# A change to a kernel

A Trainium2 kernel in raw Bass. Each change is traced through the code before it is run; then its result is given, and at the end why.

## The inputs

From the reference program:

~~~python
D_MODEL = 1024
BATCH = 1
SEQ = 512
DEPTH = 2
CHUNK = 64
N_META = 16
N_A_LAYERS = DEPTH // 2
N_B_LAYERS = DEPTH - N_A_LAYERS
S5_GROUP = 16
S5_GROUPS = D_MODEL // S5_GROUP
S5_STATE = 64
S5_MIN_STEP = 1e-3
S5_MAX_STEP = 1e-1
N_HEADS = 16
N_KV_HEADS = 4
HEAD_DIM = 64
GQ = N_HEADS // N_KV_HEADS
WINDOW = 128
WINDOW_CHUNKS = WINDOW // CHUNK
FFN_DIM = 2816
CONV_WIDTH = 3
RMS_EPS = 1e-6
NEG_INF = -1e30
kernel_name = 'yoco_s5_swa_sink_convffn_meta'
_drawn_inputs = setup_inputs
def setup_inputs(seed: int = 0) -> dict:
    key = jax.random.key(seed)
    ks = jax.random.split(key, 24)
    nrm = jax.random.normal
    f32 = jnp.float32
    D, F, G, P, Hc = D_MODEL, FFN_DIM, S5_GROUPS, S5_STATE, S5_GROUP
    qd, kvd = N_HEADS * HEAD_DIM, 2 * N_KV_HEADS * HEAD_DIM
    n_idx = jnp.arange(P, dtype=f32)
    return {
        'x': nrm(ks[0], (BATCH, SEQ, D), f32),
        'meta': nrm(ks[1], (N_META, D), f32),
        's5_norm': 1.0 + 0.02 * nrm(ks[2], (N_A_LAYERS, D), f32),
        's5_lambda_re': -0.5 + 0.01 * nrm(ks[3], (N_A_LAYERS, G, P), f32),
        's5_lambda_im': math.pi * n_idx + 0.01 * nrm(ks[4], (N_A_LAYERS, G, P), f32),
        's5_log_step': jax.random.uniform(ks[5], (N_A_LAYERS, G), f32, math.log(S5_MIN_STEP), math.log(S5_MAX_STEP)),
        's5_b_re': nrm(ks[6], (N_A_LAYERS, G, P, Hc), f32) * (2 * Hc) ** -0.5,
        's5_b_im': nrm(ks[7], (N_A_LAYERS, G, P, Hc), f32) * (2 * Hc) ** -0.5,
        's5_c_re': nrm(ks[8], (N_A_LAYERS, G, Hc, P), f32) * (2 * P) ** -0.5,
        's5_c_im': nrm(ks[9], (N_A_LAYERS, G, Hc, P), f32) * (2 * P) ** -0.5,
        's5_d': nrm(ks[10], (N_A_LAYERS, D), f32),
        's5_w_glu': nrm(ks[11], (N_A_LAYERS, D, 2 * D), f32) * D ** -0.5,
        'kv_norm': 1.0 + 0.02 * nrm(ks[12], (D,), f32),
        'w_kv': nrm(ks[13], (D, kvd), f32) * D ** -0.5,
        'attn_norm': 1.0 + 0.02 * nrm(ks[14], (N_B_LAYERS, D), f32),
        'w_q': nrm(ks[15], (N_B_LAYERS, D, qd), f32) * D ** -0.5,
        'sinks': 0.5 * nrm(ks[16], (N_B_LAYERS, N_HEADS), f32),
        'w_o': nrm(ks[17], (N_B_LAYERS, qd, D), f32) * qd ** -0.5,
        'ffn_norm': 1.0 + 0.02 * nrm(ks[18], (DEPTH, D), f32),
        'ffn_w_up': nrm(ks[19], (DEPTH, D, 2 * F), f32) * D ** -0.5,
        'ffn_conv': nrm(ks[20], (DEPTH, CONV_WIDTH, 2 * F), f32) * CONV_WIDTH ** -0.5,
        'ffn_w_down': nrm(ks[21], (DEPTH, F, D), f32) * F ** -0.5,
        'final_norm': 1.0 + 0.02 * nrm(ks[22], (D,), f32),
    }
def setup_inputs(seed=0):
    import zlib
    import numpy as np
    out = dict(_drawn_inputs(seed))
    spreads = {}
    factors = {'s5_norm': 5.671,
     's5_lambda_re': 8.0,
     's5_b_re': 2.898,
     's5_b_im': 2.92,
     's5_c_re': 2.888,
     's5_c_im': 2.876,
     'kv_norm': 8.0,
     'attn_norm': 8.0,
     'sinks': 4.288,
     'ffn_norm': 2.784,
     'final_norm': 2.825}
    for name, (base, spread) in spreads.items():
        noise = np.random.default_rng([zlib.crc32(name.encode()), seed]).standard_normal(out[name].shape)
        drawn = base * np.exp(spread * noise) if base else spread * noise
        out[name] = __import__('jax').numpy.asarray(drawn.astype(out[name].dtype))
    for name, factor in factors.items():
        out[name] = (out[name] * factor).astype(out[name].dtype)
    return out
~~~

## The kernel

This version passes the check below. Parts that the changes do not touch are left out, as marked.

~~~python
from contextlib import ExitStack
import numpy as np
import concourse.bass as bass
from concourse import mybir
F32 = mybir.dt.float32
F32R = mybir.dt.float32r
I32 = mybir.dt.int32
ACT = mybir.ActivationFunctionType
ALU = mybir.AluOpType
AX = mybir.AxisListType
P = 128
D = 1024
SEQ = 512
META = 16
L = SEQ + META
HALF = L // 2
KD = D // P
FFN = 2816
KF = FFN // P
EPS = 1e-6
G, S, HC = 64, 64, 16
T = 8
NC = L // T
# ... lines 24 to 30 stand in the diff
CH = 64
NCH = SEQ // CH
NQ = NCH + 1
BAND = 2 * CH
KEYS = BAND + META
HD = 64
HEADS = 16
KVH = 4
HP = HEADS // 2
CONV = 3
LIVE = (META - (CONV - 1)) // 4 * 4
# ... lines 42 to 55 left out
W_AT = (0, 6, 12, 17)
S_GLU = 0
S_UP0 = S_GLU + 4 * KD
S_DN0 = S_UP0 + 4 * KF
# ... lines 60 to 63 left out
S_DN1 = S_UP1 + 4 * KF
# ... lines 65 to 88 left out
def trunk(nc, x, meta, s5_norm, s5_lambda_re, s5_lambda_im, s5_log_step, s5_b_re, s5_b_im, s5_c_re, s5_c_im,
          s5_d, s5_w_glu, kv_norm, w_kv, attn_norm, w_q, sinks, w_o, ffn_norm, ffn_w_up, ffn_conv, ffn_w_down,
          final_norm, out, k_scratch, v_scratch):
    first = (nc.sbuf_base + 31) // 32 * 8
    last = nc.sbuf_usable_end // 4
    def at(name, col, cols, dtype=F32):
        assert first + col + cols <= last, name
        return nc.alloc_sbuf_tensor_at(name, [P, cols], dtype, offset=4 * (first + col))
# ... lines 97 to 104 left out
    W_RAW, W_SPL = KF * P, 2 * KF * P
    Z_K = 0
    Z_H = Z_K + 632
    Z_RAW = Z_H + KD * L
    Z_SPL = Z_RAW + W_RAW
# ... lines 110 to 117 left out
    conv_w = z.put("conv_w", 2 * 3 * 2 * KF)
# ... lines 119 to 167 left out
    phase = zc.put("phase", PAIRS * 3 * NV)[:].rearrange("p (q r c) -> p q r c", q=PAIRS, r=3)
    after = lambda r: phase[:, :, r, MID_C + 1:NV]
    before = lambda r: phase[:, :, r, 0:MID_C][:, :, ::-1]
    zprod = zc.put("zprod", 8 * NV)[:].rearrange("p (r q c) -> p r q c", r=2, q=4)
    lpow = [zc.put(f"lpow{r}", PAIRS * (T + 1))[:].rearrange("p (k q) -> p k q", k=T + 1) for r in range(2)]
    coef = [zc.put(f"coef{r}", PAIRS) for r in range(2)]
    rho = zc.put("rho", PAIRS)
# ... lines 175 to 177 left out
    ssq5 = zc.put("ssq5", T)
    rst5 = zc.put("rst5", T)
    dgain = zc.put("dgain", KD)
    cg = [t[:].rearrange("p (q h) -> p q h", q=PAIRS)
          for t in (at("cg0", Z_ZST + 1024, 512), at("cg1", Z_C + PAIRS * 3 * NV, 512))]
    zp = Zone(Z_C, PAIRS * 3 * NV)
    pm = {n: zp.put("pm_" + n, PAIRS) for n in ("lr", "li", "step", "ar", "th", "v", "n", "f", "q", "m", "a", "b",
# ... lines 185 to 187 left out
    zp = Zone(Z_C + 1024, PAIRS * 3 * NV - 1024)
# ... lines 189 to 191 left out
    g5row = zp.put("g5row", PAIRS * HC)
    pick = zp.put("pick", P)
    zh = Zone(Z_H, KD * L)
    rhot = zh.put("rhot", PAIRS * NV)[:].rearrange("p (q c) -> p q c", q=PAIRS)
    win_t = at("win_t", Z_H + 4 * L, 2 * 2 * 4 * TH)[:].rearrange("p (b r q t h) -> p b r q t h", b=2, r=2, q=4, t=T)
    gy = x_raw.rearrange("p k (n x c) -> p k n x c", n=4, x=2)
    zh = Zone(Z_H, KD * L)
    brow = [zh.put(f"brow{r}", P * HC)[:].rearrange("p (s h) -> p s h", h=HC) for r in range(2)]
    grow = at("grow", Z_SPL + W_RAW + 2048, P)
    crow = at("crow", Z_SPL + W_RAW + 2048 + P, 3 * P)
    sinkrow = at("sinkrow", Z_SPL + W_RAW + 2048 + 4 * P, HEADS)
    pads = lambda zone: [zone + (W_AT[n] + KC) * P for n in range(2)]
    kern = [at(f"kern{n}", pads(Z_SPL)[n], 2 * TH - HC) for n in range(2)]
    same = at("same", pads(Z_SPL)[0] + 2 * TH - HC, HC)
    skip = at("skip", pads(Z_RAW)[0], KD * HC)[:].rearrange("p (k h) -> p k h", k=KD)
# ... lines 207 to 216 stand in the diff
    acc = zc.put("acc", L)
    sq = tiles(zc.put("sq", 2 * L), 2)
    cbuf = tiles(zc.put("cbuf", 2 * L), 2)
    sig = tiles(zc.put("sig", 2 * L), 2)
# ... lines 221 to 229 left out
    zb = Zone(Z_A, 2 * KF * L)
# ... lines 231 to 253 left out
    with ctx:
        sem = lambda name: ctx.enter_context(nc.semaphore(name))
# ... lines 256 to 264 left out
        consts_set, par_in, rows_in, crow_in, b_in, c_in, g5_in, xt_in = (
            sem(n) for n in ("consts_set", "par_in", "rows_in", "crow_in", "b_in", "c_in", "g5_in", "xt_in"))
        x_in = [sem(f"x_in{n}") for n in range(2)]
        first_full, first_copied = sem("first_full"), sem("first_copied")
        PAR_FULL, GAIN_FULL, C_FULL, ROWS_FULL, B_FULL, CONV_FULL, U_FULL = range(1, 8)
        C_COPIED, ROWS_COPIED, CONV_COPIED, U_COPIED = 2, 3, 4, 5
        angles_ready, sincos_ready, lpow_ready, args_ready, turns_ready, ssq5_ready, rst5_ready, xn_ready = (
            sem(n) for n in ("angles_ready", "sincos_ready", "lpow_ready", "args_ready", "turns_ready", "ssq5_ready",
                             "rst5_ready", "xn_ready"))
        bbar_ready, bpad_zero, bpad_ready, rhot_ready = (
            sem(n) for n in ("bbar_ready", "bpad_zero", "bpad_ready", "rhot_ready"))
# ... lines 276 to 307 left out
                             "scaled_dve", "written"))
        block = ctx.enter_context(nc.Block())
        flat = lambda n: slot[n][:, :, :].rearrange("p a n -> p (a n)")
        PAR = [slot[2][:, 1, n * PAIRS:(n + 1) * PAIRS] for n in range(3)]
# ... lines 312 to 318 stand in the diff
        bank_of, at_bank = {}, 0
        for name in banks:
            if name[0] == "y" and name[-1] == "a" and at_bank % 2:
                at_bank += 1
# ... lines 323 to 328 left out
        v_of = lambda b: flat(b % 2)[:, V_COL:V_COL + 8 * NV]
        own = [slot[3][:, n, :] for n in range(2)]
        def bank_wait(eng, name):
            eng.wait_ge(bank_full, fill_of[name])
        def bank_gone(eng, name):
# ... lines 334 to 336 left out
            elif name[0] == "g":
# ... lines 338 to 340 left out
        def kernel_rows(eng, b):
            for t in range(T):
                src = kern_scratch[b].rearrange("g h c -> h g c")
                eng.dma_start(toep[t * HC:(t + 1) * HC, 8 * b:8 * (b + 1), :],
                              src[:, :, (T - 1 - t) * HC:(2 * T - 1 - t) * HC]).then_inc(toep_in[b], 16)
        def gelu_rows(eng, k, groups):
            for g in groups:
                eng.dma_start(x_raw[g * HC:(g + 1) * HC, k, :].rearrange("h (t c) -> h t c", t=T),
                              gelu_scratch[k].rearrange("(t h) g c -> g h t c", t=T)[g]).then_inc(gy_in[k % 4], 16)
        @block.sync
        def _(sp):
            dma = sp.dma_start
            dma(lrow[0:PAIRS, :], s5_lambda_re[0].rearrange("(q t) s -> q (t s)", t=2)).then_inc(par_in, 16)
            dma(irow[0:PAIRS, :], s5_lambda_im[0].rearrange("(q t) s -> q (t s)", t=2)).then_inc(par_in, 16)
            dma(lst[0:PAIRS, :], s5_log_step[0].rearrange("(q t) -> q t", t=2)).then_inc(par_in, 16)
            for r, c in enumerate((s5_c_re, s5_c_im)):
# ... lines 357 to 368 stand in the diff
                ).then_inc(crow_in, 16)
            dma(sinkrow[:, :], sinks[0].partition_broadcast(P)).then_inc(crow_in, 16)
            def load(buf, src, nk, split):
                if split is not None:
                    sp.wait_ge(hi_done, split)
                    sp.wait_ge(lo_done, split)
                dma(buffer_of(raw_all, buf, nk).rearrange("p (k c) -> p k c", k=nk), src).then_inc(raw_landed[buf], 16)
            def half(w, n, col):
                return w[:, n * KC:(n + 1) * KC, bass.ds(col, P)]
            for n in range(4):
                load(n, half(glu_v, n % 2, n // 2 * D), KC, None)
            def kernel_in(b):
                sp.wait_ge(kern_out[b % 2], 16 * (b // 2 + 1))
                kernel_rows(sp, b)
            def gelu_in(k):
                sp.wait_ge(gy_out[k % 4], 16 * (k // 4 + 1))
                gelu_rows(sp, k, range(SP_ROWS))
# ... lines 386 to 406 stand in the diff
                    for n in range(4):
                        split = sp.snap(i * 4 + (base + n - 3))
                        load(n, half(w, n % 2, cols[n // 2]), KC, split)
            def down(w, base):
                with sp.Fori(0, KD) as i:
                    col = sp.snap(i * P)
                    for n in range(4):
                        split = sp.snap(i * 4 + (base + n - 3))
                        load(n, w[:, W_AT[n]:W_AT[n] + DN[n], bass.ds(col, P)], DN[n], split)
            def one_stream(w, tiles, base):
                with sp.Fori(0, tiles // 2) as i:
                    cols = [sp.snap(i * (2 * P) + n * P) for n in range(2)]
                    for n in range(4):
                        split = sp.snap(i * 4 + (base + n - 3))
                        load(n, half(w, n % 2, cols[n // 2]), KC, split)
            two_streams(glu_v, 1, KD, D, S_GLU)
            two_streams(up_v[0], 0, KF, FFN, S_UP0)
            down(dn_v[0], S_DN0)
            one_stream(kv_v, 4, S_KV)
            for n in range(4):
                load(n, half(q_v, n % 2, n // 2 * P), KC, S_Q + n - 3)
            for a in range(2):
                sp.wait_ge(kv_evicted, a + 1)
                dma(k_scratch[2 * a:2 * a + 2].rearrange("t d n -> (t d) n"), kvt[:, a, :]).then_inc(k_written, 16)
            def k_load(j, scored):
                kj = k_scratch[bass.ds(j, 1)].rearrange("a d n -> (a d) n") if not isinstance(j, int) else k_scratch[j]
                if scored is not None:
                    sp.wait_ge(scores_done, scored)
                for half in range(2):
                    rows = slice(half * CH, (half + 1) * CH)
# ... lines 437 to 440 left out
                    dma(kcur[rows, :, BAND:KEYS],
                        kj[:, None, 0:META].to_broadcast([HD, NQ, META])).then_inc(k_in, 16)
            def v_load(j64, used):
                if used is not None:
                    sp.wait_ge(pv_done, used)
# ... lines 446 to 450 left out
            sp.wait_ge(k_written, 32)
            sp.wait_ge(slab_used, S_Q)
            k_load(0, None)
            sp.wait_ge(v_copied, 2)
            dma(v_scratch[META:L, :].rearrange("(n p) c -> p n c", p=P), vtok[:, 0:4, :]).then_inc(v_written, 16)
            dma(v_scratch[0:META, :], vtok[0:META, 4, :]).then_inc(v_written, 16)
            sp.wait_ge(v_written, 32)
            sp.wait_ge(pads_zero, 1)
# ... lines 459 to 471 left out
            for n in range(4):
                sp.wait_ge((scaled_act, scaled_dve)[n % 2], n // 2 + 1)
                dma(out[0, n * P:(n + 1) * P, :], otok[:, n, :]).then_inc(written, 16)
            sp.wait_ge(written, 64)
        @block.scalar
        def _(act):
            chain = Chain(act, act_chain)
            run = nc.scalar.activation
            def split(s, buf, landed, nk):
                act.wait_ge(raw_landed[buf], landed)
                act.wait_ge(slab_used, s - (NB - 1))
                run(buffer_of(w_hi_all, buf, nk), buffer_of(raw_all, buf, nk), ACT.Copy).then_inc(hi_done, 1)
            def split_at(base, m, q, nk):
                buf = q % NB
                first = base + q
                if isinstance(m, int):
                    split(first + 4 * m, buf, 4 * (first + 4 * m - buf) + 16, nk)
                else:
                    split(m * 4 + first, buf, m * 16 + (4 * (first - buf) + 16), nk)
# ... lines 491 to 493 left out
            def gelu_in(k):
                act.wait_ge(gy_out[k % 4], 16 * (k // 4 + 1))
                gelu_rows(act, k, range(SP_ROWS, 8))
            def kernel_out(b):
                act.wait_ge(kern_ready, b + 1)
                act.dma_start(kern_scratch[b].rearrange("g h c -> (g h) c"), kern[b % 2][:, :]
                              ).then_inc(kern_out[b % 2], 16)
            act.dma_start(g5row[0:2, :].rearrange("p (q h) -> p q h", h=HC),
                          s5_norm[0].rearrange("(q t h) -> t q h", t=2, h=HC)).then_inc(g5_in, 16)
# ... lines 503 to 506 left out
            chain.link(run(pm["c"][:, :], pm["a"][:, :], ACT.Sin, scale=0.5))
            chain.link(run(pm["c"][:, :], pm["c"][:, :], ACT.Square))
            run(pm["c"][:, :], pm["c"][:, :], ACT.Copy, scale=-2.0, bias=1.0).then_inc(sincos_ready, 1)
            def output_factors():
                act.wait_ge(first_full, C_FULL)
                for r in range(2):
                    run(cpow[r][:, :, 0, :], slot[1][:, r, :].rearrange("p (q h) -> p q h", q=PAIRS), ACT.Copy,
                        scale=(1.0, -1.0)[r]).then_inc(first_copied, 1)
                act.wait_ge(first_full, ROWS_FULL)
# ... lines 516 to 525 stand in the diff
                if t == T // 2:
                    act.wait_ge(x_in[1], 32)
                if t >= 2:
                    chain.wait(chain.value() - 1)
                chain.did(run(junk[0:NC, (t % 2) * D:(t % 2 + 1) * D], xc[0:NC, t * D:(t + 1) * D], ACT.Square,
                              accum_out=ssq5[0:NC, t:t + 1]))
            def input_copy(b):
                act.wait_ge(first_full, U_FULL + b)
                run(u5[:, 8 * b:8 * (b + 1), :].rearrange("p (a g) c -> p a (g c)", a=2),
                    slot[b % 2][:, :, 0:4 * NC], ACT.Copy).then_inc(first_copied, 1)
            def input_map(b):
                for r in range(2):
                    name = f"w{b}{'ab'[r]}"
                    bank_wait(act, name)
                    run(win[b][:, r].rearrange("p q s -> p (q s)"), in_bank(name), ACT.Copy).then_inc(win_copied, 1)
            def kernels(b):
                if b == 0:
                    act.wait_ge(consts_set, 4)
                if b >= 2:
                    act.wait_ge(kern_out[b % 2], 16 * (b // 2))
# ... lines 546 to 559 stand in the diff
                    act.wait_ge(args_ready, 1)
                    run(after(1), after(2), ACT.Sin, scale=-TURN)
                    chain.link(run(after(0), after(2), ACT.Sin, scale=0.5 * TURN))
# ... lines 563 to 574 stand in the diff
                ins = run(gy[:, k].rearrange("p n x c -> p x n c"),
                          slot[2][:, :, 0:4 * NC].rearrange("p x (n c) -> p x n c", n=4), ACT.Gelu_apprx_tanh)
                ins.then_inc(gy_ready, 1)
                gelu_out(k)
            def glu_operand(k):
                act.wait_ge(gy_in[k % 4], 16 * 8 * (k // 4 + 1))
                act.wait_ge(v_full, 5 + (k * L + L - 1) // (8 * P) if k < 7 else 8)
                run(xg_hi[:, k, :], x_raw[:, k, :], ACT.Copy).then_inc(glu_x_hi, 1)
            def stream(k):
                act.wait_ge(h_full, k + 1)
                run(h[:, k, 0:META + 2 * P], slot[2 + k % 2][:, 0, 0:META + 2 * P], ACT.Copy)
                run(h[:, k, META + 2 * P:L], slot[2 + k % 2][:, 1, 0:2 * P], ACT.Copy).then_inc(h_copied[k % 2], 1)
            act.wait_ge(consts_set, 1)
            for t in range(T // 2):
                squares(t)
            output_factors()
            for t in range(T // 2, T):
# ... lines 592 to 640 stand in the diff
                        if n == 2:
                            act.wait_ge(win_pool, 8 - POOL_MAPS)
                            act.wait_ge(win_dve, POOL_MAPS)
                        run(buffer_of(w_hi_all, n, KC), buffer_of(raw_all, n, KC), ACT.Copy).then_inc(hi_done, 1)
                if b >= 1:
                    gelu_in(b - 1)
                if b >= 3:
                    glu_operand(b - 3)
            gelu_in(7)
# ... lines 650 to 653 left out
            def residual(p, m, par, g):
# ... lines 655 to 658 left out
                if g is not None:
                    mi = m if isinstance(m, int) else act.snap(m)
                    run(tile_of(xa_hi, mi), tile_of(h, mi), ACT.Copy, scale=column(gain(g), mi)
                        ).then_inc(x_hi_done[p], 1)
            def rms(p):
                act.wait_ge(stat_full[p], 1)
                run(halves(rinv[:, :]), acc_of(3), ACT.Sqrt, scale=1.0 / D, bias=eps[:, :]).then_inc(stat_read[p], 1)
# ... lines 666 to 685 left out
            def up(p, l, base, before, nxt):
                real = (0, META)[l]
                def tap(q, m):
# ... lines 689 to 692 left out
                    run(cbuf[:, q, real:L], ubuf_of(q)[:, 2 + real:L + 2], ACT.Copy, scale=w).then_inc(tap_done[p], 1)
# ... lines 694 to 697 left out
                def act_copy(m):
                    act.wait_ge(act_done[p], m + 1)
                    run(tile_of(act_hi, m, real), abuf[:, real:L], ACT.Copy).then_inc(act_hi_done[p], 1)
# ... lines 701 to 745 left out
            def out_copy(m, par):
                act.wait_ge(ot_full, m + 1)
                o = otok[:, :, m * P:(m + 1) * P] if isinstance(m, int) else otok[:, :, bass.ds(act.snap(m * P), P)]
                run(o, slot[2 + par][:, 0, :].rearrange("p (n c) -> p n c", n=4), ACT.Copy).then_inc(ot_copied, 1)
            def attention():
                rms("dn0")
                for k in range(KD):
                    if k % 2 == 0:
                        split_at(S_KV, 0, 4 + k // 2, KC)
                    run(xq_hi[:, k, :], h[:, k, :], ACT.Copy, scale=gain(G_ATT)[:, k:k + 1]).then_inc(xq_hi_done, 1)
# ... lines 756 to 758 left out
                run(vtok[:, 0:4, :].rearrange("p n (a c) -> p a n c", a=2),
                    slot[2][:, :, :].rearrange("p a (n c) -> p a n c", n=4), ACT.Copy).then_inc(v_copied, 1)
                run(vtok[0:META, 4, :], slot[3][0:META, 0, 0:2 * P], ACT.Copy).then_inc(v_copied, 1)
                def heads(j, hp, par):
# ... lines 763 to 775 left out
                    run(tile_of(ao_hi, hp, 0, META), slot[3][:, 0, 0:META], ACT.Copy).then_inc(ao_hi_done, 1)
# ... lines 777 to 800 left out
            run(rinv[:, 0:4], slot[3][:, 1, 0:4], ACT.Sqrt, scale=1.0 / D, bias=eps[:, :]).then_inc(fin_rms, 1)
            act.wait_ge(fin_rinv, 1)
            for n in (0, 2):
                run(otok[:, n, :], otok[:, n, :], ACT.Copy, scale=rinv[:, n:n + 1]).then_inc(scaled_act, 1)
        @block.tensor
        def _(pe):
# ... lines 807 to 818 left out
            ins.then_inc(first_full, 1)
            pe.wait_ge(g5_in, 16)
            mm(slot[2][:, 0, :], pick[0:2, :], g5row[0:2, :], start=True, stop=True).then_inc(first_full, 1)
# ... lines 822 to 829 left out
            ins.then_inc(first_full, 1)
            pe.wait_ge(rows_in, 16 * 7)
            pe.wait_ge(angles_ready, 1)
            tr(ROWS[:, 0:7 * KD], grow[0:7 * KD, :], ident[0:7 * KD, 0:7 * KD]).then_inc(first_full, 1)
# ... lines 834 to 838 left out
            ins.then_inc(first_full, 1)
            pe.wait_ge(crow_in, 32)
            pe.wait_ge(first_copied, ROWS_COPIED)
# ... lines 842 to 844 left out
            ins.then_inc(first_full, 1)
            def inputs(b):
                if b == 0:
                    pe.wait_ge(xn_ready, T)
                pe.wait_ge(first_copied, U_COPIED + b - 2 if b >= 2 else C_COPIED)
# ... lines 850 to 852 left out
                ins.then_inc(first_full, 1)
            def input_map(b):
                pe.wait_ge(*((win_dve, b + 1) if b < POOL_MAPS else (win_pool, b + 1 - POOL_MAPS)))
                if b == 0:
                    pe.wait_ge(first_copied, CONV_COPIED)
                for r in range(2):
                    ps = begin_bank(f"w{b}{'ab'[r]}")
                    for q in range(4):
                        ins = tr(ps[:, q * P:(q + 1) * P], win_t[:, b % 2, r, q].rearrange("p t h -> p (t h)"),
                                 ident[:, :])
                    ins.then_inc(bank_full, 1)
            def additions(b):
                for x in "ab":
                    bank_gone(pe, f"w{b}{x}")
                if b < 2:
                    pe.wait_ge(first_copied, U_COPIED + 7)
                else:
                    pe.wait_ge(z_ready, b - 1)
                for q in range(4):
                    for r in range(2):
                        for t in range(2):
                            col = V_COL + (r * 4 + q) * NV
                            ins = mm(flat(b % 2)[t * S:(t + 1) * S, col:col + NV],
                                     win[b][:, r, q, t * S:(t + 1) * S],
                                     u5[:, 2 * (4 * b + q) + t, 0:NV], start=True, stop=True)
                ins.then_inc(v_full, 1)
            def kernels(b):
                pe.wait_ge(skip_ready, 1)
                pe.wait_ge(bpad_ready, 1)
                pe.wait_ge(cpow_ready, b + 1)
                ps = begin_bank(f"g{b}")
                rows = lambda n: slice(n * 2 * HC, (n + 1) * 2 * HC)
                for r in range(2):
                    for n in range(4):
                        mm(ps[rows(n), 0:TH], bpad[r][:, 4 * b + n].rearrange("p g h -> p (g h)"),
                           cpow[r][:, 4 * b + n, 0:T, :].rearrange("p k h -> p (k h)"), start=r == 0, stop=False)
                for n in range(4):
                    ins = mm(ps[rows(n), 0:HC], ident[:, rows(n)], skip[:, b, :], start=False, stop=True)
                ins.then_inc(bank_full, 1)
            def outputs(k):
# ... lines 893 to 895 left out
                for n in range(4):
                    o = lambda x, rows: ps[x][rows, n * NC:(n + 1) * NC]
                    for x in range(2):
                        g = 8 * k + 2 * n + x
                        for rows in (slice(0, S), slice(S, P)):
                            mm(o(x, rows), toep[:, g, rows], u5[:, g, :], start=True, stop=False)
                    for r in range(2):
                        for x in range(2):
                            part = slice(x * S, (x + 1) * S)
                            w = cpow[r][part, 4 * k + n, 1:T + 1, :].rearrange("p k h -> p (k h)")
                            for rows in (slice(0, S), slice(S, P)):
                                ins = mm(o(x, rows), w[:, rows], zst[part, k % 3, r, n, :], start=False, stop=r == 1)
                            if n == 3 and r == 1:
                                ins.then_inc(bank_full, 1)
            def stream(k):
                ps = slot[2 + k % 2]
                if k == 0:
                    for x in "ab":
                        bank_gone(pe, f"y7{x}")
                elif k == 1:
                    pe.wait_ge(z_ready, 8)
                else:
                    pe.wait_ge(h_copied[k % 2], k // 2)
                tr(ps[:, 0, 0:META], xt_meta[0:META, k * P:(k + 1) * P], ident[0:META, 0:META])
                for n in range(4):
# ... lines 921 to 964 stand in the diff
                nk = sum(chunks)
                start, stop = part or (0, nk)
                k = 0
                for c, tiles_in_c in enumerate(chunks):
                    for kc in range(tiles_in_c):
                        if start <= k < stop:
# ... lines 971 to 976 left out
                            for n, (w, xx) in enumerate(((hi, x_hi), (hi, x_lo), (lo, x_hi))):
                                for half, (a, b) in enumerate(tokens):
                                    ins = mm(slot[dst][:, half, 0:b - a], w, xx[:, k, a:b],
# ... lines 980 to 988 left out
            def statistics(p):
                pe.wait_ge(acc_done[p], KD)
                for half in range(2):
                    ins = mm(slot[3][:, half, 0:HALF], ones[:, :], acc[:, half * HALF:(half + 1) * HALF],
# ... lines 993 to 997 left out
            def glu_pair(m, e):
                def column(q, part=None, used=(1, 1)):
                    slab(m * 4 + (S_GLU + 2 * q), (KC, KC), 2 * q, 2 * e + q, xg_hi, xg_lo,
                         ready=glu_ready if isinstance(m, int) and m == 0 and q == 0 else None, part=part, used=used)
# ... lines 1002 to 1039 left out
            def down(p, base, before, tokens, hook=None):
                def act_ready(k):
                    if k == 0 or k >= W_AT[3]:
                        pe.wait_ge(act_hi_done[before], max(k + 1, W_AT[3]))
                        pe.wait_ge(act_lo_done[before], max(k + 1, W_AT[3]))
                def tile(m, e):
                    if isinstance(m, int) and m < 2:
                        pe.wait_ge(up_evicted[before], 2 * KF - 1 + e)
# ... lines 1048 to 1058 left out
            def attention():
# ... lines 1060 to 1089 left out
                def heads(j, hp, e, ahead):
# ... lines 1091 to 1110 left out
                    def product(t):
                        pe.wait_ge(pt_copied, hp * GRP + (t + 1))
                        for n in range(GRP):
                            blk = GRP * t + n
                            for half in range(2):
                                part = slice(half * HD, (half + 1) * HD)
# ... lines 1117 to 1146 left out
                def o_tile(m, e):
# ... lines 1148 to 1154 left out
                    slab(m * 2 + S_O, (KC, KC), 2 * e, e, ao_hi, ao_lo, tokens=LIVE_TOKENS,
                         part=(HP - 1, HP) if isinstance(m, int) and m == 0 else None)
# ... lines 1157 to 1165 left out
            def out_tile(m, e):
                pe.wait_ge(hg_done, m + 1)
                if isinstance(m, int) and m < 2:
                    pe.wait_ge(act_hi_done["up1"], KF)
# ... lines 1170 to 1189 left out
        def _(dve):
# ... lines 1191 to 1227 left out
            dve.wait_ge(first_full, PAR_FULL)
# ... lines 1229 to 1232 left out
            link(tt(a["th"], a["li"], a["step"], ALU.mult))
# ... lines 1234 to 1239 left out
            for part in (PI2_B, PI2_C):
                stt(a["a"], a["n"], -part, a["a"], ALU.mult, ALU.add)
                link(stt(turn8[:, :], a["m"], -part / 8, turn8[:, :], ALU.mult, ALU.add))
            ts(a["a"], a["a"], -PI_IN, PI_IN, ALU.max, ALU.min).then_inc(angles_ready, 1)
            exp_small(a["mag"], a["ar"], a["v"], a["n"], a["f"], a["q"], pi[:, :])
            tt(rho[:, :], a["mag"], a["mag"], ALU.mult)
            tt(a["d"], a["lr"], a["lr"], ALU.mult)
            link(tt(a["th"], a["li"], a["li"], ALU.mult))
            tt(rho[:, :], rho[:, :], rho[:, :], ALU.mult)
# ... lines 1249 to 1254 left out
            for n in (1, 2, 4):
                cmul([lpow[r][:, n + 1:2 * n + 1, :] for r in range(2)], [lpow[r][:, 1:n + 1, :] for r in range(2)],
                     [lpow[r][:, n:n + 1, :].to_broadcast([P, n, PAIRS]) for r in range(2)], ltmp_of(n))
            ts(turn8[:, :], turn8[:, :], float(1 / (2 * np.pi)), None, ALU.mult)
            tt(rho[:, :], rho[:, :], rho[:, :], ALU.mult).then_inc(lpow_ready, 1)
            nc.vector.reciprocal(a["d"], a["d"])
# ... lines 1261 to 1268 left out
            link(tt(coef[1][:, :], a["ci"], a["d"], ALU.mult))
            dve.wait_ge(first_full, GAIN_FULL)
            for r in range(2):
                ins = tt(cg[r], coef[r][:, :, None].to_broadcast([P, PAIRS, HC]), GAIN, ALU.mult)
# ... lines 1273 to 1280 stand in the diff
            link(nc.vector.memset(rhot[:, :, 0:1], 0.0))
            for r in range(2):
# ... lines 1283 to 1288 stand in the diff
                        chunk8[:, None, :].to_broadcast([P, PAIRS, MID_C]), ALU.mult))
                link(ts(after(1), after(2), MAGIC, None, ALU.add))
                stt(after(2), after(1), MAGIC, after(2), ALU.subtract, ALU.subtract).then_inc(args_ready, 1)
                nc.vector.memset(phase[:, :, 0, MID_C], 1.0)
                nc.vector.memset(phase[:, :, 1:3, MID_C], 0.0)
            def in_map(b):
                if b >= 2:
                    bank_wait(dve, f"w{b - 2}b")
                lp = [own[0][:, r * T * PAIRS:(r + 1) * T * PAIRS].rearrange("p (k q) -> p k q", k=T)
                      [:, T - 1::-1, 4 * b:4 * b + 4].rearrange("p t q -> p q t")[:, :, :, None]
                      .to_broadcast([P, 4, T, HC]) for r in range(2)]
                bb = [bbar[r][:, 4 * b:4 * b + 4, None, :].to_broadcast([P, 4, T, HC]) for r in range(2)]
# ... lines 1301 to 1303 left out
                tt(o[1], lp[0], bb[1], ALU.mult)
                link(tt(tmp, lp[1], bb[1], ALU.mult))
                link(tt(o[0], o[0], tmp, ALU.subtract))
                link(tt(tmp, lp[1], bb[0], ALU.mult))
# ... lines 1308 to 1316 stand in the diff
                q4 = slice(4 * b, 4 * b + 4)
                shaped = lambda t: t.rearrange("p (r q c) -> p r q c", r=2, q=4)
                v, o = shaped(v_of(b)), shaped(flat(3)[:, 0:8 * NV])
                cos = phase[:, q4, 0, :][:, None].to_broadcast([P, 2, 4, NV])
                sines = lambda planes: phase[:, q4, planes, :].rearrange("p q r c -> p r q c")
                tt(zprod, v, cos, ALU.mult)
                link(tt(o, v[:, ::-1], sines(slice(1, 3)), ALU.mult))
                link(tt(v, zprod, o, ALU.add))
                for r in range(2):
                    ins = nc.vector.tensor_tensor_scan(
                        flat(3)[:, r * 4 * NV:(r + 1) * 4 * NV], rhot[:, q4, :].rearrange("p q c -> p (q c)"),
                        v_of(b)[:, r * 4 * NV:(r + 1) * 4 * NV], 0.0, ALU.mult, ALU.add)
                link(ins)
                tt(zprod, o, cos, ALU.mult)
                link(tt(v, o[:, ::-1], sines(slice(2, 0, -1)), ALU.mult))
                if b >= 3:
                    bank_wait(dve, f"y{b - 3}b")
                tt(zst[:, b % 3, :, :, 1:NC], zprod, v, ALU.add).then_inc(z_ready, 1)
# ... lines 1335 to 1351 left out
            def update(p, m, e, g, last_slab):
                dve.wait_ge(slab_used, last_slab)
                first, product = {"dn0": (0, acc_of), "o": (LIVE, live_of), "dn1": (META, real_of)}[p]
                hm = halves(tile_of(h, m, first))
# ... lines 1356 to 1360 left out
            def inverse_rms(p, scaled=False):
                dve.wait_ge(stat_read[p], 1)
                nc.vector.reciprocal(rinv[:, :], rinv[:, :]).then_inc(rinv_ready[p], 1)
# ... lines 1364 to 1389 left out
            def up(p, l, before):
                inverse_rms(before)
                per = 3
                def tile(m):
                    w = lambda q, t: column(cw[:, l, t, :], m if q == 0 else (m + KF if isinstance(m, int)
                                                                              else dve.snap(m + KF)))
                    first = isinstance(m, int) and m == 0
# ... lines 1397 to 1428 left out
            def attention():
# ... lines 1430 to 1440 left out
                def q_out(hp, e):
# ... lines 1442 to 1444 left out
                    for x in range(2):
                        part = slice(x * HD, (x + 1) * HD)
# ... lines 1447 to 1451 left out
                def heads(hp, e, ahead):
# ... lines 1453 to 1461 left out
                    def denominators(t):
# ... lines 1463 to 1465 left out
                        nc.vector.reciprocal(rden[:, e, three], rden[:, e, three]).then_inc(rden_ready, 1)
# ... lines 1467 to 1512 left out
            nc.vector.reciprocal(rinv[:, 0:4], rinv[:, 0:4]).then_inc(fin_rinv, 1)
# ... lines 1514 to 1518 left out
        def _(pool):
# ... lines 1520 to 1528 left out
            nc.gpsimd.tensor_copy(pick[0:2, :].rearrange("p (t s) -> p t s", t=2),
                                  ident[0:2, 0:2, None].to_broadcast([2, 2, S])).then_inc(consts_set, 1)
# ... lines 1531 to 1542 left out
            pool.wait_ge(first_copied, ROWS_COPIED)
            link(tt(dgain[:, :], gains[:, 5 * KD:6 * KD], gains[:, 6 * KD:7 * KD], ALU.mult))
            tt(skip, dgain[:, :, None].to_broadcast([P, KD, HC]), same[:, None, :].to_broadcast([P, KD, HC]), ALU.mult
               ).then_inc(skip_ready, 1)
            pool.wait_ge(lpow_ready, 1)
            pool.wait_ge(first_copied, C_COPIED)
            def output_maps(b):
                q4 = slice(4 * b, 4 * b + 4)
                c0 = [cpow[r][:, q4, 0, None, :].to_broadcast([P, 4, T, HC]) for r in range(2)]
                lp = [lpow[r][:, 1:T + 1, q4].rearrange("p k q -> p q k")[:, :, :, None].to_broadcast([P, 4, T, HC])
                      for r in range(2)]
                o = [cpow[r][:, q4, 1:T + 1, :] for r in range(2)]
                tmp = ptmp[:, :].rearrange("p (q k h) -> p q k h", q=4, k=T)
                tt(o[0], c0[0], lp[0], ALU.mult)
                link(tt(tmp, c0[1], lp[1], ALU.mult))
                tt(o[1], c0[1], lp[0], ALU.mult)
                link(tt(o[0], o[0], tmp, ALU.add))
                link(tt(tmp, c0[0], lp[1], ALU.mult))
                tt(o[1], o[1], tmp, ALU.subtract).then_inc(cpow_ready, 1)
                pool.wait_ge(cpow_ready, b + 1)
            def input_maps(b):
                bank_wait(pool, f"w{b - 2}b")
                lp = [lpow[r][:, T - 1::-1, 4 * b:4 * b + 4].rearrange("p t q -> p q t")[:, :, :, None]
                      .to_broadcast([P, 4, T, HC]) for r in range(2)]
                bb = [bbar[r][:, 4 * b:4 * b + 4, None, :].to_broadcast([P, 4, T, HC]) for r in range(2)]
# ... lines 1568 to 1572 left out
                link(tt(o[0], o[0], tmp, ALU.subtract))
                link(tt(tmp, lp[1], bb[0], ALU.mult))
                tt(o[1], o[1], tmp, ALU.add).then_inc(win_pool, 1)
                pool.wait_ge(win_pool, b + 1 - POOL_MAPS)
# ... lines 1577 to 1586 stand in the diff
                tt(buffer_of(w_lo_all, buf, nk), buffer_of(raw_all, buf, nk), f32(buffer_of(w_hi_all, buf, nk)),
                   ALU.subtract).then_inc(lo_done, 1)
            def add_square(p, m, par):
                pool.wait_ge(sq_done[p], m + 1)
# ... lines 1591 to 1608 left out
            def glu(m, e, last):
# ... lines 1610 to 1620 left out
            def up(p, base, before):
# ... lines 1622 to 1633 left out
            def distances(half):
# ... lines 1635 to 1638 left out
                part, io = slice(half * CH, (half + 1) * CH), nc.gpsimd.iota
# ... lines 1640 to 1642 left out
                io(d[part, NCH, BAND:KEYS], pattern=[[-1, META]], base=0, channel_multiplier=1).then_inc(dint_set, 1)
                pool.wait_ge(dint_set, half + 1)
            def down(p, base, nxt):
                def tile(m, e, last):
                    if is0(m):
                        pool.wait_ge(act_done[{"dn0": "up0", "dn1": "up1"}[p]], KF)
# ... lines 1649 to 1726 left out
~~~

## The check

Each version is built for the chip and then run in the instruction-level simulator with its race detector on. The run must end, and the outputs must be finite and agree with the reference within bounds. A version can fail by a data race, a semaphore race, a deadlock, NaN or inf, wrong values, a read of memory that it has not written, or a refusal by the build. The simulator fills memory that was never written with NaN and refuses most reads of bytes that still belong to an earlier tile.

## Change 1, to the kernel above

~~~diff
--- before.py
+++ after.py
@@ -24,7 +24,7 @@
 PAIRS = G // 2
 POOL_MAPS = 6
 V_COL = 512 - 7 * (NC - 1)
-SP_ROWS = 5
+SP_ROWS = 4
 NV = NC - 1
 MID_C = NV // 2
 TH = T * HC
@@ -207,10 +207,9 @@
     kern_scratch = nc.dram_tensor("kern_scratch", (8, 8, HC, 2 * TH - HC), F32, kind="Internal").ap()
     gelu_scratch = nc.dram_tensor("gelu_scratch", (8, P, 8, NC), F32, kind="Internal").ap()
     craw = [at(f"craw{r}", Z_SPL + W_AT[r] * P, KD * S)[:].rearrange("p (e s) -> p e s", e=KD) for r in range(2)]
-    bbar = [at(f"bbar{r}", Z_SPL + W_AT[2 + r] * P, PAIRS * HC)[:].rearrange("p (q h) -> p q h", q=PAIRS)
-            for r in range(2)]
-    bpad = [at(f"bpad{r}", Z_SPL + W_RAW + 1024 * r, PAIRS * 2 * HC)[:].rearrange("p (q g h) -> p q g h", q=PAIRS, g=2)
-            for r in range(2)]
+    bbar_all = at("bbar", Z_SPL + W_AT[2] * P, 2 * PAIRS * HC)[:].rearrange("p (r q h) -> p r q h", r=2, q=PAIRS)
+    bpad_all = at("bpad", Z_SPL + W_RAW, 4 * PAIRS * HC)[:].rearrange("p (r q g h) -> p r q g h", r=2, q=PAIRS, g=2)
+    bbar, bpad = ([t[:, r] for r in range(2)] for t in (bbar_all, bpad_all))
     zc = Zone(Z_C, C_COLS)
     rinv = zc.put("rinv", L)
     rinv8 = zc.put("rinv8", L)
@@ -312,7 +311,7 @@
         ROWS = slot[2][:, 1, P:512]
         GAIN = slot[2][:, 0, :].rearrange("p (q h) -> p q h", q=PAIRS)
         B_RAW = [slot[3][:, r, :].rearrange("p (h q) -> p q h", q=PAIRS) for r in range(2)]
-        ORDER = "w0 g0 w1 g1 w2 g2 w3 g3 w4 g4 w5 y0 g5 y1 w6 y2 w7 y3 g6 y4 y5 g7 y6 y7"
+        ORDER = "w0 g0 w1 w2 w3 g1 w4 g2 w5 g3 y0 g4 y1 g5 y2 g6 y3 g7 w6 y4 w7 y5 y6 y7"
         banks = []
         for step in ORDER.split():
             banks += [step] if step[0] == "g" else [step + "a", step + "b"]
@@ -357,12 +356,16 @@
                 dma(craw[r].rearrange("p e s -> p (e s)"),
                     c[0].rearrange("g h s -> (g h) s").rearrange("(p e) s -> p (e s)", e=KD)).then_inc(c_in, 16)
             dma(xc[0:2, :], meta.rearrange("(c t) d -> c (t d)", t=T)).then_inc(x_in[0], 16)
-            for n in range(4):
+            def input_in(n):
                 cols = slice(n * T // 4 * D, (n + 1) * T // 4 * D)
                 dma(xc[2:NC, cols], x[0].rearrange("(c t) d -> c (t d)", t=T)[:, cols]).then_inc(x_in[n // 2], 16)
+            input_in(0)
+            input_in(1)
             for r, b in enumerate((s5_b_re, s5_b_im)):
                 dma(brow[r][0:PAIRS].rearrange("p s h -> p (s h)"), b[0].rearrange("(q t) s h -> q (t s h)", t=2)
                     ).then_inc(b_in, 16)
+            input_in(2)
+            input_in(3)
             sp.wait_ge(x_in[1], 32)
             dma(crow[0:4 * KF, :].rearrange("q (r p) -> q r p", r=3),
                 ffn_conv.rearrange("l t (m p) -> (l t m) p", p=P).rearrange("(r q) p -> q r p", r=3)
@@ -386,21 +389,18 @@
             def stream_in(n):
                 dma(xt[:, n * D:(n + 1) * D], x[0, n * P:(n + 1) * P, :]).then_inc(xt_in, 16)
             sp.wait_ge(first_full, U_FULL + 7)
-            for b in range(5):
+            for b in range(4):
                 kernel_in(b)
-            gelu_in(0)
-            kernel_in(5)
-            gelu_in(1)
-            gelu_in(2)
-            gelu_in(3)
-            kernel_in(6)
-            gelu_in(4)
-            kernel_in(7)
-            for k in (5, 6, 7):
+            for b in range(4, 8):
+                gelu_in(b - 4)
+                kernel_in(b)
+            for k in range(4, 7):
                 gelu_in(k)
+            bank_wait(sp, "y3b")
             dma(xt_meta[0:META, :], meta).then_inc(xt_in, 16)
             for n in range(4):
                 stream_in(n)
+            gelu_in(7)
             def two_streams(w, start, turns, other, base):
                 with sp.Fori(start, turns) as i:
                     cols = [sp.snap(i * P + c) for c in (0, other)]
@@ -516,10 +516,12 @@
                 run(gains[:, :], ROWS[:, 0:7 * KD], ACT.Copy).then_inc(first_copied, 1)
             def conv_rows():
                 act.wait_ge(first_full, CONV_FULL)
+                run(conv_w[:, :], ROWS[:, 7 * KD:7 * KD + 12 * KF], ACT.Copy).then_inc(first_copied, 1)
+            def sink_rows():
+                act.wait_ge(crow_in, 32)
                 for half in range(2):
                     part = slice(half * CH, (half + 1) * CH)
                     run(sink[part, :], sinkrow[part, :].rearrange("p (a b) -> p a b", b=2)[:, :, half], ACT.Copy)
-                run(conv_w[:, :], ROWS[:, 7 * KD:7 * KD + 12 * KF], ACT.Copy).then_inc(first_copied, 1)
             def squares(t):
                 if t == 0:
                     act.wait_ge(x_in[0], 48)
@@ -546,14 +548,12 @@
                 name = f"g{b}"
                 bank_wait(act, name)
                 run(kern[b % 2][:, TH - HC:], in_bank(name)[:, 0:TH], ACT.Copy).then_inc(kern_ready, 1)
-                kernel_out(b)
             def padded_b():
                 act.wait_ge(bpad_zero, 1)
                 act.wait_ge(bbar_ready, 1)
-                for r in range(2):
-                    for g2 in range(2):
-                        part = slice(g2 * S, (g2 + 1) * S)
-                        ins = run(bpad[r][part, :, g2, :], bbar[r][part, :, :], ACT.Copy)
+                for g2 in range(2):
+                    part = slice(g2 * S, (g2 + 1) * S)
+                    ins = run(bpad_all[part, :, :, g2, :], bbar_all[part], ACT.Copy)
                 ins.then_inc(bpad_ready, 1)
             def turns(step):
                 if step == 0:
@@ -563,12 +563,15 @@
                 elif step == 1:
                     chain.link(run(after(0), after(0), ACT.Square))
                     chain.link(run(after(0), after(0), ACT.Copy, scale=-2.0, bias=1.0))
-                elif step == 2:
-                    run(before(0), after(0), ACT.Copy)
-                    run(before(1), after(1), ACT.Copy, scale=-1.0)
-                else:
-                    run(before(2), after(1), ACT.Copy)
-                    run(after(2), after(1), ACT.Copy, scale=-1.0).then_inc(turns_ready, 1)
+            def mirror(half):
+                q16 = slice(half * PAIRS // 2, (half + 1) * PAIRS // 2)
+                run(before(0)[:, q16], after(0)[:, q16], ACT.Copy)
+                run(before(1)[:, q16], after(1)[:, q16], ACT.Copy, scale=-1.0)
+                run(before(2)[:, q16], after(1)[:, q16], ACT.Copy)
+                run(after(2)[:, q16], after(1)[:, q16], ACT.Copy, scale=-1.0).then_inc(turns_ready, 1)
+            def decay(first, last):
+                run(rhot[:, first:last, 1:NV], rho[:, first:last, None].to_broadcast([P, last - first, NV - 1]), ACT.Copy
+                    ).then_inc(rhot_ready, 1)
             def gelu(k):
                 for x in range(2):
                     bank_wait(act, f"y{k}{'ab'[x]}")
@@ -592,49 +595,51 @@
                 squares(t)
             chain.sync()
             run(ssq5[0:NC, :], ssq5[0:NC, :], ACT.Sqrt, scale=1.0 / D, bias=eps[0:NC, :]).then_inc(ssq5_ready, 1)
+            conv_rows()
             act.wait_ge(rst5_ready, 1)
             for t in range(T):
                 run(xn[0:NC, :, t, :], xc[0:NC, t * D:(t + 1) * D].rearrange("c (g h) -> c g h", g=G), ACT.Copy,
                     scale=rst5[0:NC, t:t + 1]).then_inc(xn_ready, 1)
-            conv_rows()
-            padded_b()
+            act.wait_ge(xn_ready, T)
+            input_map(0)
             input_copy(0)
             input_copy(1)
-            act.wait_ge(xn_ready, T)
-            input_map(0)
+            padded_b()
             kernels(0)
-            turns(0)
+            input_map(1)
+            kernel_out(0)
             input_copy(2)
             input_copy(3)
-            input_map(1)
+            input_map(2)
+            turns(0)
+            input_map(3)
             kernels(1)
+            input_copy(4)
+            kernel_out(1)
+            input_copy(5)
             turns(1)
-            input_copy(4)
-            input_copy(5)
-            input_map(2)
-            kernels(2)
             input_copy(6)
             input_copy(7)
-            turns(2)
-            input_map(3)
+            mirror(0)
+            input_map(4)
+            act.wait_ge(first_full, B_FULL)
+            decay(0, 8)
+            kernels(2)
+            input_map(5)
+            kernel_out(2)
             kernels(3)
-            turns(3)
-            act.wait_ge(first_full, B_FULL)
-            run(rhot[:, :, 1:NV], rho[:, :, None].to_broadcast([P, PAIRS, NV - 1]), ACT.Copy).then_inc(rhot_ready, 1)
-            input_map(4)
-            kernels(4)
-            input_map(5)
+            mirror(1)
+            kernel_out(3)
+            decay(8, PAIRS)
+            sink_rows()
             run(ssq5[:, 0:1], eps[:, :], ACT.Gelu_apprx_tanh)
             for b in range(8):
                 gelu(b)
-                if b == 0:
-                    kernels(5)
-                if b in (1, 2):
-                    input_map(b + 5)
-                if b == 3:
-                    kernels(6)
-                if b == 5:
-                    kernels(7)
+                if b < 4:
+                    kernels(b + 4)
+                    kernel_out(b + 4)
+                if b in (3, 4):
+                    input_map(b + 3)
                 if b == 4:
                     for n in range(NB):
                         act.wait_ge(raw_landed[n], 16)
@@ -921,44 +926,44 @@
                     col = (META, META + P, 0, P)[n]
                     ins = tr(ps[:, n // 2, col:col + P], xt[:, n * D + k * P:n * D + (k + 1) * P], ident[:, :])
                 ins.then_inc(h_full, 1)
+            input_map(0)
             inputs(0)
             inputs(1)
-            input_map(0)
             kernels(0)
+            input_map(1)
             inputs(2)
             inputs(3)
-            input_map(1)
-            kernels(1)
+            input_map(2)
+            input_map(3)
             inputs(4)
             inputs(5)
-            input_map(2)
-            kernels(2)
+            kernels(1)
             inputs(6)
             inputs(7)
+            input_map(4)
             additions(0)
-            input_map(3)
+            additions(1)
+            kernels(2)
+            input_map(5)
             kernels(3)
-            additions(1)
-            input_map(4)
-            kernels(4)
-            input_map(5)
             additions(2)
             outputs(0)
-            kernels(5)
+            kernels(4)
             additions(3)
             outputs(1)
-            input_map(6)
+            kernels(5)
             additions(4)
             outputs(2)
-            input_map(7)
+            kernels(6)
             additions(5)
             outputs(3)
-            kernels(6)
+            kernels(7)
+            input_map(6)
             additions(6)
             outputs(4)
+            input_map(7)
             additions(7)
             outputs(5)
-            kernels(7)
             outputs(6)
             outputs(7)
             def slab(s, chunks, buf, dst, x_hi, x_lo, ready=None, part=None, tokens=ALL_TOKENS, used=(1,) * 4):
@@ -1273,8 +1278,6 @@
             link(ins)
             dve.wait_ge(first_full, B_FULL)
             dve.wait_ge(first_full, C_FULL)
-            dve.wait_ge(ssq5_ready, 1)
-            nc.vector.reciprocal(rst5[0:NC, :], ssq5[0:NC, :]).then_inc(rst5_ready, 1)
             cmul([bbar[r][:, :, :] for r in range(2)], cg, B_RAW,
                  [ltmp[r][:, :].rearrange("p (q h) -> p q h", q=PAIRS) for r in range(2)])
             nc.vector.memset(zst[:, :, :, :, 0:1].rearrange("p u r q c -> p (u r q) c"), 0.0)
@@ -1283,6 +1286,8 @@
                 ins = copy(own[0][:, r * T * PAIRS:(r + 1) * T * PAIRS], lpow[r][:, 0:T, :].rearrange("p k q -> p (k q)"))
             ins.then_inc(bbar_ready, 1)
             dve.wait_ge(bbar_ready, 1)
+            dve.wait_ge(ssq5_ready, 1)
+            nc.vector.reciprocal(rst5[0:NC, :], ssq5[0:NC, :]).then_inc(rst5_ready, 1)
             def turn_shares():
                 dve.wait_ge(consts_set, 3)
                 link(tt(after(2), turn8[:, :, None].to_broadcast([P, PAIRS, MID_C]),
@@ -1308,9 +1313,8 @@
                 tt(o[1], o[1], tmp, ALU.add).then_inc(win_dve, 1)
                 dve.wait_ge(win_dve, b + 1)
             def states(b):
-                if b == 0:
-                    dve.wait_ge(turns_ready, 1)
-                    dve.wait_ge(rhot_ready, 1)
+                dve.wait_ge(turns_ready, 1 if b < 4 else 2)
+                dve.wait_ge(rhot_ready, 1 if b < 2 else 2)
                 dve.wait_ge(v_full, b + 1)
                 if b >= 1:
                     dve.wait_ge(z_ready, b)
@@ -1577,10 +1581,10 @@
             for b in range(6):
                 output_maps(b)
             pool.wait_ge(bbar_ready, 1)
+            output_maps(6)
+            output_maps(7)
             input_maps(6)
             input_maps(7)
-            output_maps(6)
-            output_maps(7)
             bank_wait(pool, "g7")
             def low(s, buf, nk):
                 pool.wait_ge(hi_done, s + 1)
~~~

### Trace

1. Hunks in order.
 - `SP_ROWS` 5→4: moves one row DMA per k from SP to ACT.
 - `bbar_all`, `bpad_all`: one tensor each over both parts; `bbar[1]` moves.
 - `ORDER`: new bank sequence.
 - SP: b loads between x chunks; `kernel_in`/`gelu_in` order; `bank_wait(sp, "y3b")`; xt loads before `gelu_in(7)`.
 - ACT: `sink_rows` split from `conv_rows`; `kernel_out` separated; `padded_b` in two instructions; `mirror` in halves, `decay` in two parts; new schedule.
 - PE: new schedule.
 - DVE: `rst5` after `bbar_ready`; threshold waits in `states`.
 - Pool: `output_maps(6)`, `(7)` before `input_maps`.

2. Rows. SP takes `range(4)` and ACT `range(4, 8)`: 8 DMAs, 128 per k, matching `16 * 8 * (k // 4 + 1)`. Can k=7 fill the wait of k=3 on `gy_in[3]`? k=7 needs `gy_out[3]` at 32, hence `gelu(7)`, which ACT issues after `glu_operand(3)` at b=6. It cannot.

3. Addresses, in columns from Z_SPL with KC=4 as `pads` suggests. craw: 0..512 and 768..1280. kern: 512..752 and 1280..1520. bbar_all: 1536..2560; before, 1536..2048 and 2176..2688. bpad_all: 2816..4864, the same bytes as before. New bytes for bbar are 2048..2176, the tail of buffer 2; nothing printed lives there. First hi writes: buffer 2 covers 1536..2048 and buffer 3 covers 2176..2688, both behind `win_pool` 2 and `win_dve` 6, so every map reader is done; the ACT reader `padded_b` is covered by `bpad_ready`, which PE waits for before it fills g0, and by ACT's own wait for g0.

4. `padded_b` operands: [64, r, q, h] on both sides, 2×32×16, partition step one row, three free dims on ScalarE in SBUF. Legal. `bpad_zero` and `bbar_ready` are still waited, and `bpad_ready` rises once, after the last.

5. SP loads. `x_in[0]` gets meta plus chunks 0, 1 = 48; `x_in[1]` gets 32. ACT waits the same totals. `b_in` still gets two increments.

6. `first_copied`: `output_factors` and gains give 3, `conv_rows` 4, `input_copy(b)` 5+b. PE `input_map(0)` waits 4 before overwriting slot 2, and `inputs(2)` waits 5 = copy 0. Could `conv_rows` before the `rst5_ready` wait block? It needs CONV_FULL, whose printed PE waits are `crow_in` and ROWS_COPIED, neither depending on rst5. DVE in turn needs B_FULL and `ssq5_ready`, both earlier.

7. `sink_rows` now reads `sinkrow` late, after an own `crow_in` wait at 32 (two DMAs, the full count). The bytes are 5376..5392, i.e. 2560 into the low half, inside w_lo buffer 3. Its overwriter `low` waits `bank_wait(pool, "g7")` and `hi_done`; the hi copies follow `sink_rows` on ACT, whose queue is strict FIFO in the Trainium skill's PSUM page. Closed.

8. Bank order. PE calls: w0 g0 w1 w2 w3 g1 w4 g2 w5 g3 y0 g4 y1 g5 y2 g6 y3 g7 w6 y4 w7 y5 y6 y7, identical to `ORDER`. ACT reads: maps 0, kernels 0, maps 1, 2, 3, kernels 1, map 4, kernels 2, map 5, kernels 3, then gelu(b) with kernels(b+4), map 6 after kernels 7, map 7 after gelu 4. Same order. `gelu` reads both banks of slot 2, so the rotation is taken as two banks: w0a 0, w0b 1, g0 0, w1a 1, w1b 0, … g3 1, y0 0/1, g4 0, y1 0/1 (skip), … g7 0, w6a 1, w6b 0, y4 0/1, w7 0/1. Each predecessor is read earlier in ACT order.

9. First deadlock pass. ACT: `input_map(0)` needs w0; PE issues it before `inputs(0)`. `input_copy(0)`, `(1)` need first_full 7, 8: next on PE. `kernels(0)` on PE needs `bpad_ready`, and ACT does `padded_b` just before its own `kernels(0)`. w1b needs g0 gone, which is done. PE `inputs(2)`, `(3)` want copies 0, 1. `input_map(2)`, `(3)` want maps 1, 2. No cycle.

10. `turns(0)` waits `args_ready`; the DVE call order is left out. In the old version `turns(0)` preceded ACT `input_map(1)`, on which w2 and so `in_map(4)` depended, so `turn_shares` precedes `in_map(4)`. Everything DVE needs up to there (w0b, w1b) now fills before `turns(0)`.

11. Middle pass. PE `additions(0)` waits first_copied 12: all `input_copy` precede `mirror(0)`, and `inputs(7)` precedes `input_map(4)`. `additions(2)` waits z_ready 1, so `states(0)` needs turns_ready 1, rhot_ready 1, v_full 1. ACT gives the first two by `mirror(0)` and `decay(0, 8)` before `kernels(2)`, with no wait on PE's `additions(2)`. `in_map(5)` waits w3b, already filled. No cycle.

12. Last pass. `additions(6)` waits map 6, issued on ACT after `kernels(7)`; PE issues g7 and w6 before it. w7 waits y4 gone = gelu(4); `outputs(4)` precedes it. `additions(7)` needs z_ready 6, so `states(5)`, which waits y2b: done. `glu_operand(0)` at b=3 needs v_full 5 = `additions(4)`, before `outputs(2)`. No cycle.

13. `states` thresholds. b<4 uses q 0..15 = `mirror(0)`; b=4 uses 16..19 and waits 2. rhot: b=0, 1 use q<8 = `decay(0, 8)`; b≥2 waits 2. `mirror` reads after(0) following a `chain.link`, and before(2) is written from after(1), not from after(2); halves are disjoint in q. `decay` follows B_FULL, so brow, sharing Z_H, is read.

14. kern buffers. `kernels(2)` waits `kern_out[0]` 16; `kernel_out(0)` was issued after `input_map(1)`. `kernels(3)` follows `kernel_out(1)`; `kernels(4)` and `(5)` follow outs 2, 3. Each `kernel_out(b)` waits `kern_ready` b+1. SP `kernel_in(4)` after `gelu_in(0)` matches ACT gelu(0), kernels(4), out 4; likewise to 7. toep is complete for `outputs(b)` without a loop.

15. xt loads now run before `gelu(7)` is known finished. Does xt overlay live bytes? Its address is left out. The preceding `gelu_in(6)` wait already implies `outputs(6)` complete, and `bank_wait(sp, "y3b")` states y3b directly. The 4096 columns of xt equal toep groups 0..31, read by outputs 0..3, which fits that wait. Nothing printed contradicts it.

16. DVE: `ssq5_ready` no longer precedes the bbar product, the memsets and the own copy. rhot's bytes were brow's, ordered by B_FULL; bbar's printed neighbours do not overlap; where `junk` sits is left out. ACT still gets rst5 before xn, and the later table-load write to `ssq5[:, 0:1]` follows `rst5_ready`.

17. Pool: `output_maps(6)`, `(7)` have no wait on w banks; `input_maps(6)`, `(7)` still wait w4b, w5b. PE wants g7 before w6, so the new order suits it. `low` starts after g7, now earlier; bpad is last read by g7, and grow and crow far before.

18. Weighing: no printed line yields a fault. The riskiest access is the early xt load, held by `bank_wait(sp, "y3b")` and the `gelu_in(6)` wait; next the late `sinkrow` read, held by `hi_done`. A pass is expected, with residual risk of a data race in unseen placements.

Verdict before the run: it passes the check (chance of passing: 82 in 100).

### Result

The version passed the check. It also gave the right result on a Trainium2 chip.

## Why change 1 passed

A near version deadlocked:

~~~text
DeadlockException: Deadlock detected!
simulate(): machine quiescent with 53 timeline(s) still parked — deadlock:
  core 0 I-193: parked on SemWait { wait: SyncWait { sync_type: semaphore, id: 120, ant_name: Some("first_full"), wait_mode: sem_ge_imm, wait_value: Some(14), wait_reg: None }, receive_overhead_ns: 0 }
  core 0 I-2454: parked on SemWait { wait: SyncWait { sync_type: semaphore, id: 138, ant_name: Some("kern_ready"), wait_mode: sem_ge_imm, wait_value: Some(1), wait_reg: None }, receive_overhead_ns: 29 }
~~~

From that version to this one (the hunks that bear on the fault; 6 others are left out):

~~~diff
--- before.py
+++ after.py
@@ -607,6 +606,7 @@
             input_copy(1)
             padded_b()
+            kernels(0)
             input_map(1)
-            kernels(0)
+            kernel_out(0)
             input_copy(2)
             input_copy(3)
~~~

Every PE fill of a bank must wait for the bank's previous reader, so ACT may not wait for a bank's next fill before it has read the one before. The near version broke this at the start. With two banks rotating (partly left out), `w0a` takes 0, `w0b` 1, `g0` 0, `w1a` 1 and `w1b` 0, so `w1b` cannot be filled until g0 has been read. In this version `padded_b()` is followed by `kernels(0)` and only then `input_map(1)`, so `kern_ready` rises before ACT waits for `w1b`.

The near version ran `input_map(1)` first. ACT waited for `w1b`, PE waited for g0's reader, and that reader, `kernels(0)`, stood behind ACT's wait. The message fits: I-2454 waits for `kern_ready` 1, likely PE's wait before `w1b`. I-193 waits for `first_full` 14, which is SP's `U_FULL + 7`, a count PE could no longer reach. The rule comes from the code: `begin_bank` order on PE against the program order of ACT's queue.

Splitting `kernel_out` from `kernels` is safe because each `kernel_out(b)` still waits for `kern_ready` b + 1 and is issued before `kernels(b + 2)`, which waits for it. The chip run also gave the right result.

The trace in hindsight. The forecast was right. Steps 8 and 9 decided it: step 8 matched PE's calls, `ORDER` and ACT's reads, and step 9 closed the exact failing place with "w1b needs g0 gone, which is done". The two-bank rotation in step 8, the DVE call order in step 10, the address of `xt` in step 15 and the place of `junk` in step 16 rested on left-out lines. The passing run settles these doubts for this schedule.

To carry over. When PSUM bank uses are reordered across engines, list for each bank the fill order on PE and the read order on the draining engine. A reader placed behind a wait for a later fill of its own bank is a deadlock when that fill waits for the reader.
